# A change to a kernel

A Trainium2 kernel in raw Bass. Each change is traced through the code before it is run; then its result is given, and at the end why.

## The inputs

From the reference program:

~~~python
D_MODEL = 1024
BATCH = 1
SEQ = 512
DEPTH = 2
DEC_BATCH = 8
DEC_SEQ = 4
PAST_LEN = 4096
PAGE_SIZE = 128
N_EVEN = (DEPTH + 1) // 2
N_ODD = DEPTH // 2
N_VMIX = max(N_ODD - 1, 0)
MIX_A = D_MODEL // 2
H_A = 4
DV_A = MIX_A // H_A
DK_A = DV_A // 2
KA_DIM = H_A * DK_A
GK_RANK = 16
GK_NORM = 16.0
MIX_B = D_MODEL - MIX_A
H_B = 4
DV_B = MIX_B // H_B
N_B = 128
KB_DIM = H_B * N_B
SPLIT_SIZES = (KA_DIM, KA_DIM, MIX_A, MIX_A, GK_RANK, KB_DIM, KB_DIM, MIX_B, MIX_B)
IN_EVEN = sum(SPLIT_SIZES)
CHUNK = 64
LB_FLOOR = 1e-20
N_C = 64
H_C = D_MODEL // N_C
D_DECAY_LORA = 64
D_AAA_LORA = 64
D_MV_LORA = 32
D_GATE_LORA = 128
FFN_DIM = -(-8 * D_MODEL // (3 * 256)) * 256
PLE_DIM = 256
RMS_EPS = 1e-6
GN_EPS = 64e-5
kernel_name = 'gla_hgrn2_rwkv7_hybrid_step'
~~~

The reference program's inputs, by name, type and shape:

~~~text
x_prompt: float32 [1, 512, 1024]
x_sample: float32 [8, 4, 1024]
p_prompt: float32 [2, 1, 512, 256]
p_sample: float32 [2, 8, 4, 256]
state_gla: float32 [1, 8, 4, 64, 128]
state_hgrn: float32 [1, 8, 4, 128, 128]
state_rwkv: float32 [1, 8, 16, 64, 64]
state_shift: float32 [1, 8, 1024]
norm_mix: float32 [2, 1024]
norm_ffn: float32 [2, 1024]
norm_ple: float32 [2, 1024]
norm_final: float32 [1024]
w_in_even: float32 [1, 1024, 3600]
w_gk2: float32 [1, 16, 256]
b_gk: float32 [1, 256]
gla_norm: float32 [1, 128]
hgrn_gamma: float32 [1, 512]
hgrn_norm: float32 [1, 128]
w_out_even: float32 [1, 1024, 1024]
rw_mu: float32 [1, 6, 1024]
rw_wr: float32 [1, 1024, 1024]
rw_wk: float32 [1, 1024, 1024]
rw_wv: float32 [1, 1024, 1024]
rw_wo: float32 [1, 1024, 1024]
rw_w0: float32 [1, 1024]
rw_w1: float32 [1, 1024, 64]
rw_w2: float32 [1, 64, 1024]
rw_a0: float32 [1, 1024]
rw_a1: float32 [1, 1024, 64]
rw_a2: float32 [1, 64, 1024]
rw_v0: float32 [0, 1024]
rw_v1: float32 [0, 1024, 32]
rw_v2: float32 [0, 32, 1024]
rw_g1: float32 [1, 1024, 128]
rw_g2: float32 [1, 128, 1024]
rw_kk: float32 [1, 1024]
rw_ka: float32 [1, 1024]
rw_rk: float32 [1, 16, 64]
rw_lnw: float32 [1, 1024]
rw_lnb: float32 [1, 1024]
w_ffn_gate: float32 [2, 1024, 2816]
w_ffn_up: float32 [2, 1024, 2816]
w_ffn_down: float32 [2, 2816, 1024]
w_ple: float32 [2, 256, 1024]
w_ple_gate: float32 [2, 1024, 1024]
~~~

## The kernel

This version passes the check below. Parts that the changes do not touch are left out, as marked.

~~~python
from contextlib import ExitStack
import numpy as np
import concourse.bass as bass
from concourse import mybir
F32 = mybir.dt.float32
F32R = mybir.dt.float32r
ACT = mybir.ActivationFunctionType
ALU = mybir.AluOpType
ds = bass.ds
P = 128
D = 1024
KT = D // P
TP = 512
NB, ST = 8, 4
TS = NB * ST
T = TP + TS
TH = T // 2
# ... lines 18 to 21 left out
HA, DKA, HB, NBK, DV = 4, 64, 4, 128, 128
KTILES = HA * DKA // P + HB
# ... lines 24 to 28 left out
HC, NC = 16, 64
CO = 32
NCO = T // CO
GN_EPS = 64e-5
class Signal:
    def __init__(self, sem, name, seen, known):
        self.sem, self.name, self.seen, self.known, self.n = sem, name, seen, known, 0
    def done(self, step):
        self.n += 1
        assert (self.name, step) not in self.seen, (self.name, step)
        self.seen[self.name, step] = self.n
        return self.sem, 1
    def loaded(self, step):
        self.n += 16
        self.seen[self.name, step] = self.n
        return self.sem, 16
    def at(self, step):
        if self.known is not None:
            return self.sem, self.known[self.name, step]
        return self.sem, 1
# ... lines 49 to 51 left out
VCOL = {}
# ... lines 53 to 82 left out
def head_spread():
    return (np.arange(HC)[:, None] == np.arange(D)[None, :] // NC).astype(np.float32)
TABC = 1104
def trunk(nc, a, o, known, seen, stop=99):
    ctx = ExitStack()
    with ctx:
# ... lines 89 to 110 left out
        eps_rms, eps_gn, bias17 = eps[:, 0:1], eps[:, 1:2], eps[:, 2:3]
        tab = sb("tables", [P, TABC])
        MIXC = 30016
        mix_byte = (nc.sbuf_base + 31) // 32 * 32
        mix = sb("mix", [P, MIXC])
        ps = ctx.enter_context(nc.psum_tensor("ps", [P, 8, 512], F32))
        def col(name, i=0):
            half, at, _ = VCOL[name]
            return vec[:, half, at + i:at + i + 1]
# ... lines 120 to 122 left out
        mm_ok = [sem("productA"), sem("productB")]
        bank_free = [sem("banksA_read"), sem("banksB_read")]
# ... lines 125 to 163 left out
        used = {}
# ... lines 165 to 195 left out
        def act_head(act, name, s, i):
# ... lines 197 to 205 left out
        def ahead(split, eng, name, s, i, last):
            if not last:
                split(eng, name, s, i + 1)
                return
            at = order.index(name) + 1
            while at < len(order) and len(stages[order[at]][1]) <= s:
                at += 1
            if at < len(order):
                split(eng, order[at], s, 0)
# ... lines 215 to 242 left out
        def out2(s):
            return ps[:, 2 * s:2 * s + 2, 0:TH]
        def two(ap):
            return ap.rearrange("p (h t) -> p h t", h=2)
# ... lines 247 to 259 left out
        kk = cols(22 * T, KTILES, T)
# ... lines 261 to 268 left out
        sq = cols(34 * T, 2, T)
        rstd = cols(36 * T, 2, T)
        nrm = cols(38 * T, 2, T)
# ... lines 272 to 619 left out
        def dve_scores(dve):
# ... lines 621 to 623 left out
            def factors(n):
# ... lines 625 to 724 left out
        def pe_chunks(pe):
# ... lines 726 to 737 left out
            for c in range(NCE):
# ... lines 739 to 752 left out
                if c > 0:
                    even, odd = [0, 2], [1, 3]
                    for i, h in enumerate((even if r == 0 else odd) + [4, 5, 6, 7] + (odd if r == 0 else even)):
# ... lines 756 to 759 left out
                        mm = pe.matmul(ps[:, b0, h * CE:(h + 1) * CE], state[c % 2][r0:r0 + dk, kt, :],
                                       qq[r0:r0 + dk, kt, c * CE:(c + 1) * CE], start=False, stop=True,
                                       skip_group_check=True)
# ... lines 763 to 767 left out
            for kt in range(KTILES):
# ... lines 769 to 780 left out
                for h in heads_of[kt]:
# ... lines 782 to 786 left out
                    for b in range(NB):
                        mm = pe.matmul(ps[:, 3, h * TS + b * ST:h * TS + (b + 1) * ST], sst[kt][r0:r0 + dk, b, :],
                                       qq[r0:r0 + dk, kt, TP + b * ST:TP + (b + 1) * ST], start=False, stop=True,
                                       skip_group_check=True)
# ... lines 791 to 877 left out
        def act_gate(act):
            act.wait_ge(*E4.act.at("os"))
            act.activation(sq[:, 0, :], oT[:, 0, :], ACT.Square).then_inc(*E5.act.done("sq0"))
            for h in range(8):
# ... lines 882 to 889 left out
                act.activation(two(rstd[:, h % 2, :]), ps[:, 4 + 2 * (h % 2):6 + 2 * (h % 2), 0:TH], ACT.Ln,
                               bias=eps_rms, scale=1.0 / DV).then_inc(*E5.act.done(f"m{h}"))
# ... lines 892 to 975 left out
        def tail_of(i):
            S = Section(f"ple_in{i}")
            last = [(bank_free[s], used[f"up{i}0"][s]) for s in range(2)]
# ... lines 979 to 1014 left out
            def act_split(act):
                act.wait_ge(*S.dve.at("t4"))
                act.activation(ple[:, 0, :, :], pf, ACT.Copy).then_inc(*S.act.done("head"))
                act.wait_ge(*S.dma.at("p"))
                act.activation(plew[:, 0, :, :], plew_raw[:, :, :], ACT.Copy).then_inc(*S.act.done("wh"))
            def up(half):
# ... lines 1021 to 1024 left out
                def act_part(act):
                    def body(j, last):
                        act.wait_ge(mm_ok[0], used[name][0] + j + 1)
                        ahead(act_head, act, name, 0, j, last)
                        act.wait_ge(prod_ok, base + j)
                        act.activation(two(act_out), out2(0), ACT.Silu).then_inc(bank_free[0], 1)
                        act.wait_ge(bank_free[0], used[name][0] + j + 1)
                        act.sem_inc(silu_ok, 1)
                        act.wait_ge(mm_ok[1], used[name][1] + j + 1)
                        ahead(act_head, act, name, 1, j, last)
                        act.wait_ge(prod_ok, base + j + 1)
                        act.activation(hid[:, 0, ds(j, 1), :], prod.unsqueeze(1), ACT.Copy).then_inc(hhead_ok, 1)
                    each(act, FT, name, body)
                def dve_part(dve):
                    def body(j, last):
                        ahead(dve_rest, dve, name, 0, j, last)
                        dve.wait_ge(bank_free[0], used[name][0] + j + 1)
                        dve.wait_ge(mm_ok[1], used[name][1] + j + 1)
                        dve.wait_ge(hrest_ok, base + j)
                        dve.tensor_tensor(two(prod), two(act_out), out2(1), ALU.mult).then_inc(prod_ok, 1)
                        dve.wait_ge(prod_ok, base + j + 1)
                        dve.sem_inc(bank_free[1], 1)
                        ahead(dve_rest, dve, name, 1, j, last)
                        dve.wait_ge(hhead_ok, base + j + 1)
                        dve.tensor_tensor(hid[:, 1, ds(j, 1), :], prod.unsqueeze(1),
                                          hid[:, 0, ds(j, 1), :].bitcast(F32), ALU.subtract).then_inc(hrest_ok, 1)
# ... lines 1051 to 1074 left out
            def act_ple(act):
                for j, it, s in tiles:
                    act.wait_ge(mm_ok[s], used[name][s] + it + 1)
# ... lines 1078 to 1080 left out
                    act.activation(two(sig_out[:, s, :]), out2(s), ACT.Sigmoid).then_inc(bank_free[s], 1)
# ... lines 1082 to 1086 left out
            def dve_ple(dve):
                clear_sum(dve, norm_n)
                for j, it, s in tiles:
# ... lines 1090 to 1092 left out
                    dve.wait_ge(bank_free[s], used[name][s] + it + 1)
# ... lines 1094 to 1098 left out
                    dve.tensor_tensor(hT[:, j, :], hT[:, j, :], prod, ALU.add).then_inc(added_ok, 1)
# ... lines 1100 to 1104 left out
        def act_final(act):
            for j, (tt, half) in enumerate((t, k) for t in range(5) for k in range(2)):
                n = P if tt < 4 else TS
                act.wait_ge(*F.pe.at(f"t{j}"))
                act.activation(ytok[0:n, tt, half * 512:half * 512 + 512], ps[0:n, 4 + j % 4, :], ACT.Copy).then_inc(
                    *F.act.done(f"t{j}"))
        def pe_final(pe):
            pe.wait_ge(*norm_y.s.act.at("ln"))
            for j, (tt, half) in enumerate((t, k) for t in range(5) for k in range(2)):
                n = P if tt < 4 else TS
# ... lines 1115 to 1122 left out
        def pool_final(pool):
# ... lines 1124 to 1126 left out
            pool.wait_ge(*F.act.at("t9"))
            pool.dma_start(o["y_sample"].rearrange("b t d -> (b t) d"), ytok[0:TS, 4, :]).then_inc(out_sem, 16)
            pool.wait_ge(out_sem, 16 * OUTS)
            pool.wait_ge(prompt_out, 16 * KTILES)
            pool.wait_ge(gla_out, 16 * 4)
            pool.wait_ge(hgrn_out, 16 * 4)
        O0 = Section("odd_mix")
# ... lines 1134 to 1141 stand in the diff
        hs = mix[:, 0:8704].rearrange("p (i n v) -> p i n v", i=KT, n=NCO)[:, :, 0:NB, :]
        SC0 = 26112
        ymix = cols(SC0, 2, T)
        t1, t2, e1, e2 = (cols(SC0 + (2 + i) * T, T) for i in range(4))
        gs = cols(SC0 + 6 * T, T)
        omka = mix[:, SC0 + 7 * T:SC0 + 7 * T + KT]
        shT = mix[:, SC0 + 7 * T + 8:SC0 + 7 * T + 88]
        hst = mix[:, SC0:SC0 + 512].rearrange("p (i v) -> p i v", i=KT)
        rb_ = mix[:, SC0 + 512:SC0 + 1536].rearrange("p (g i v) -> p g i v", g=2, i=KT)
        lio = mix[:, SC0 + 1536:SC0 + 1536 + 1024]
        rts = mix[:, SC0 + 2560:SC0 + 3072].rearrange("p (i s t) -> p i s t", i=KT, s=2)
        wc = raw[:, :, D + TH:D + TH + 96].rearrange("p s (i n) -> p s i n", i=4)
# ... lines 1154 to 1162 left out
        resetO = tab[:, 0:T]
        s16 = tab[0:HC, 0:T]
        same = tab[:, 544:672]
        lvO = tab[:, 672:832].rearrange("p (l t) -> p l t", l=5)
        scm = tab[:, 832:960].rearrange("p (m t) -> p m t", m=2)
        hsel = tab[:, 960:1088].rearrange("p (k h) -> p k h", k=KT)
        batO = tab[:, 1088:1096]
        chunked = lambda ap: ap.rearrange("p (n t) -> p n t", t=CO)
        def act_mix(act):
            act.wait_ge(added_ok, 9)
            for i in range(2):
                act.wait_ge(mm_ok[i], used["rw_r"][i])
            act.dma_start(tab[:, 0:1096], a["odd_tables"]).then_inc(*O0.dma.loaded("tab"))
            act.dma_start(w1, a["rw_w1"][0].rearrange("(k p) n -> p k n", p=P)).then_inc(*O0.dma.loaded("w1"))
            act.dma_start(a1, a["rw_a1"][0].rearrange("(k p) n -> p k n", p=P)).then_inc(*O0.dma.loaded("a1"))
            act.dma_start(w2, a["rw_w2"][0]).then_inc(*O0.dma.loaded("w2"))
            act.dma_start(a2, a["rw_a2"][0]).then_inc(*O0.dma.loaded("all"))
        def act_mix2(act):
            act.wait_ge(*O0.pe.at(f"mix{KT - 1}"))
            act.activation(lw_.rearrange("p (h t) -> p h t", h=2), ps[0:64, 4:6, 0:TH], ACT.Tanh).then_inc(
                *O0.act.done("lw"))
            act.wait_ge(*O0.pe.at(f"mix{2 * KT - 1}"))
            act.activation(la_.rearrange("p (h t) -> p h t", h=2), ps[0:64, 6:8, 0:TH], ACT.Copy).then_inc(
                *O0.act.done("la"))
            for i in range(KT):
# ... lines 1188 to 1191 left out
                act.activation(two((t1, t2)[i % 2]), ps[:, b0:b0 + 2, 0:TH], ACT.Sigmoid, bias=col("rw_w0", i)).then_inc(
                    *O0.act.done(f"w{i}"))
                act.wait_ge(*O0.pe.at(f"a2{i}"))
                act.activation(two((e1, e2)[i % 2]), ps[:, 4 + b0:6 + b0, 0:TH], ACT.Sigmoid, bias=col("rw_a0", i)).then_inc(
                    *O0.act.done(f"a{i}"))
        def dve_mix(dve):
# ... lines 1198 to 1203 left out
            last = vec[:, 1, VCOL["state_shift"][1]:VCOL["state_shift"][1] + 64].rearrange("p (b k) -> p k b", k=KT)
            for k in range(KT):
                x4 = xn[:, k, TP:T].rearrange("p (b t) -> p b t", t=ST)
                d4 = dx[:, k, TP:T].rearrange("p (b t) -> p b t", t=ST)
                dve.tensor_tensor(d4[:, :, 1:ST], x4[:, :, 0:ST - 1], x4[:, :, 1:ST], ALU.subtract)
                dve.tensor_tensor(d4[:, :, 0], last[:, k, :], x4[:, :, 0], ALU.subtract)
                mm = dve.tensor_copy(shT[:, KT:KT + 64].rearrange("p (b k) -> p k b", k=KT)[:, k, :],
                                     x4[:, :, ST - 1])
            mm.then_inc(*O0.dve.done("dx"))
            dve.wait_ge(*O0.dve.at("dx"))
            dve.tensor_scalar(omka, vec[:, 1, VCOL["rw_ka"][1]:VCOL["rw_ka"][1] + KT], -1.0, 1.0, ALU.mult,
                              ALU.add).then_inc(*O0.dve.done("omka"))
            for m, name in ((1, "lw"), (4, "la")):
                for k in range(KT):
                    j = (0 if m == 1 else KT) + k
                    if j >= 2:
                        dve.wait_ge(*O0.pe.at(f"mix{j - 2}"))
                    dve.scalar_tensor_tensor(out=ymix[:, k % 2, :], in0=dx[:, k, :], scalar=col("rw_mu", 8 * m + k),
                                             in1=xn[:, k, :], op0=ALU.mult, op1=ALU.add).then_inc(
                        *O0.dve.done(f"mix{j}"))
            dve.wait_ge(*O0.pe.at("shift"))
            dve.tensor_copy(lioS, ps[0:72, 3, 0:P]).then_inc(*O0.dve.done("shift"))
# ... lines 1226 to 1240 stand in the diff
            for m, w in enumerate((w1, a1)):
                for k in range(KT):
                    j = m * KT + k
                    pe.wait_ge(*O0.dve.at(f"mix{j}"))
                    for h in range(2):
                        mm = pe.matmul(ps[0:64, 4 + 2 * m + h, 0:TH], w[:, k, :], ymix[:, k % 2, h * TH:(h + 1) * TH],
                                       start=k == 0, stop=k == KT - 1)
                    mm.then_inc(*O0.pe.done(f"mix{j}"))
            for s in range(2):
                pe.wait_ge(bank_free[s], used["rw_r"][s])
# ... lines 1251 to 1253 left out
            for i in range(KT):
# ... lines 1255 to 1257 left out
                for w, x, b, name in ((w2, lw_, b0, "w2"), (a2, la_, 4 + b0, "a2")):
                    for h in range(2):
                        mm = pe.matmul(ps[:, b + h, 0:TH], w[:, i * P:(i + 1) * P], x[:, h * TH:(h + 1) * TH],
# ... lines 1261 to 1271 left out
        def mixed(dve, name, k):
# ... lines 1273 to 1276 left out
            else:
                dve.wait_ge(*O0.pe.at(f"mix{2 * KT - 1}"))
            dve.scalar_tensor_tensor(out=ymixes[k % 3], in0=two(dx[:, k, :]),
                                     scalar=col("rw_mu", 8 * mixes[name] + k), in1=two(xn[:, k, :]), op0=ALU.mult,
                                     op1=ALU.add).then_inc(*O1.dve.done(f"{name}y{k}"))
        def dve_x(dve, name):
            for k in range(3):
                mixed(dve, name, k)
            for k in range(KT):
                dve.wait_ge(*O1.act.at(f"{name}h{k}"))
                dve.tensor_tensor(two(xl[:, k, :]), ymixes[k % 3], two(xh[:, k, :].bitcast(F32)),
                                  ALU.subtract).then_inc(*O1.dve.done(f"{name}l{k}"))
                if k + 3 < KT:
                    mixed(dve, name, k + 3)
        def act_x(act, name):
# ... lines 1292 to 1296 left out
            for k in range(KT):
                if at > 0 and k < KT - 1:
                    act.wait_ge(x_free, (KT - 1) * (at - 1) + k + 1)
                elif at > 0:
                    for s in range(2):
                        act.wait_ge(mm_ok[s], used[name][s])
                act.wait_ge(*O1.dve.at(f"{name}y{k}"))
                act.activation(two(xh[:, k, :]), ymixes[k % 3], ACT.Copy).then_inc(*O1.act.done(f"{name}h{k}"))
# ... lines 1305 to 1308 left out
        def units_of(name):
            n, units = stages[name]
            return [(i, s, len(units) * i + s, i == n - 1) for i in range(n) for s in range(len(units))]
        def plain(eng_split, name):
            def run(eng):
                for i, s, t, last in units_of(name):
                    eng.wait_ge(mm_ok[s], used[name][s] + i + 1)
                    ahead(eng_split, eng, name, s, i, last)
            return run
        def dve_r(dve):
            for i, s, t, last in units_of("rw_r"):
                if t == KT - 1:
                    dve_x(dve, "rw_k")
                dve.wait_ge(mm_ok[s], used["rw_r"][s] + i + 1)
                ahead(dve_rest, dve, "rw_r", s, i, last)
        def act_r(act):
            for i, s, t, last in units_of("rw_r"):
                if t == KT - 1:
# ... lines 1327 to 1337 stand in the diff
                    act_x(act, "rw_g1")
                act.wait_ge(mm_ok[s], used["rw_k"][s] + i + 1)
                ahead(act_head, act, "rw_k", s, i, last)
                if t == KT - 1:
# ... lines 1342 to 1360 stand in the diff
                if t == 0:
                    pe.wait_ge(*O0.act.at(f"a{KT - 1}"))
                else:
                    k_sums(pe, t - 1)
            pe_stage(pe, "rw_g1", x_ready("rw_g1"), freed=True)
            unit_products(pe, "rw_v", 0, 0, x_ready("rw_v"))
# ... lines 1367 to 1376 stand in the diff
                mm = pe.matmul(ps[0:HC, 6 + h, 0:TH], hsel[:, t, :], t2s[:, h * TH:(h + 1) * TH], start=t == 0,
                               stop=t == KT - 1)
            mm.then_inc(*O1.pe.done(f"s{t}"))
        t2s = ymix[:, 0, :]
        def dve_k(dve):
            for i, s, t, last in units_of("rw_k"):
                if t == KT - 1:
                    dve_x(dve, "rw_g1")
                dve.wait_ge(mm_ok[s], used["rw_k"][s] + i + 1)
                ahead(dve_rest, dve, "rw_k", s, i, last)
# ... lines 1387 to 1427 stand in the diff
                act.wait_ge(mm_ok[s], used["rw_g1"][s] + i + 1)
                ahead(act_head, act, "rw_g1", s, i, last)
                act.activation(two(gs), out2(s), ACT.Sigmoid).then_inc(bank_free[s], 1)
        def dve_v(dve):
            for i, s, t, last in units_of("rw_v"):
                dve.wait_ge(mm_ok[s], used["rw_v"][s] + i + 1)
                ahead(dve_rest, dve, "rw_v", s, i, last)
# ... lines 1435 to 1440 stand in the diff
            dict(tensor=pe_mix, scalar=act_mix2, vector=dve_mix, gpsimd=pool_shift),
# ... lines 1442 to 1448 stand in the diff
        slot_out = [sem("state_out_even"), sem("state_out_odd")]
        id32 = mix[:, SC0 + 3072:SC0 + 3072 + CO]
        g2, spread = mix[:, 21760:21760 + D], mix[0:HC, 21760 + D:21760 + 2 * D]
        heads2 = [(g, i) for i in range(KT) for g in range(2)]
        def quad_shape(q):
            return (list(range(4)), P, 2, P) if q < QUADS else ([0], 64, 1, TS)
# ... lines 1455 to 1460 left out
        def blocks(ap, q):
            js, pr, ncp, _ = quad_shape(q)
            return ap[0:pr, 0:256 * ncp].rearrange("p (c t) -> p c t", t=CO)
        def at_block(ap, tile, cp, i):
            c = (cp * KT + i) * CO
            return ap[32 * tile:32 * tile + 32, c:c + CO]
        vus = [vu, mix[:, 21760:23808].rearrange("p (c g i v) -> p c g i v", c=2, g=2, i=KT)]
# ... lines 1468 to 1491 left out
            return {"sc": lambda: f"sc{q}{x[0]}{x[1]}", "st": lambda: f"st{x}", "rts": lambda: "rts"}.get(
                kind, lambda: f"{kind}{q}{x}")()
        def taken(by, q, kind, x):
            return (O2.act if by == "act" else O2.dve).at(part_name(q, kind, x))
        def pe_prepare(pe, q):
            js, pr, ncp, nt = quad_shape(q)
# ... lines 1498 to 1504 stand in the diff
                out = ps[:, bank, :]
                if kind == "sc":
                    cp, g = x
                    for i in range(KT):
                        for par in range(min(2, len(js))):
                            n = 4 * q + 2 * cp + par
                            mm = pe.matmul(out[64 * par:64 * par + 64, i * 64:(i + 1) * 64],
                                           kb[64 * g:64 * g + 64, i, n, :, :], qr[64 * g:64 * g + 64, i, n, :, :],
# ... lines 1513 to 1516 left out
                elif kind == "kt":
                    n = 4 * q + 2 * (x // 2)
                    for i in range(4):
                        mm = pe.transpose(out[0:pr, i * P:(i + 1) * P], kb[:, 4 * (x % 2) + i, n:n + (pr // 64), :, :],
# ... lines 1521 to 1549 left out
        def act_prepare(act, q):
            js, pr, ncp, nt = quad_shape(q)
            for kind, x, by, bank in parts_of(q):
                if by == "act":
                    name = part_name(q, kind, x)
                    act.wait_ge(*O2.pe.at(name))
                    if kind == "vt":
                        for j in js:
                            act.activation(
                                vus[q % 2][64 * (j % 2):64 * (j % 2) + 32, j // 2, :, 0:4, :].rearrange("p g i v -> p i g v"),
                                ps[32 * j:32 * j + 32, bank, :].rearrange("p (i g v) -> p i g v", i=4, g=2),
                                ACT.Copy).then_inc(*O2.act.done(name if j == js[-1] else f"vt{q}_{j}"))
                    elif kind == "kt":
# ... lines 1563 to 1565 left out
                        act.activation(dst, ps[0:pr, bank, :].rearrange("p (i g c) -> p i g c", i=4, g=2),
                                       ACT.Copy).then_inc(*O2.act.done(name))
                    elif kind == "P":
                        act.activation(pp[0:pr, 0:256 * ncp], ps[0:pr, bank, 0:256 * ncp], ACT.Copy).then_inc(
                            *O2.act.done(name))
                    else:
                        act.activation(hs[:, :, x, :], ps[:, bank, :].rearrange("p (i v) -> p i v", i=KT),
                                       ACT.Copy).then_inc(*O2.act.done(name))
                yield
        def dve_prepare(dve, q):
# ... lines 1576 to 1586 left out
            for kind, x, by, bank in parts_of(q):
                if by == "dve":
                    name = part_name(q, kind, x)
                    dve.wait_ge(*O2.pe.at(name))
                    if kind == "sc":
# ... lines 1592 to 1595 left out
                        if x == (ncp - 1, 1):
# ... lines 1597 to 1608 left out
                            dve.tensor_tensor(blocks(xTq, q), id32[0:pr].unsqueeze(1).to_broadcast([pr, nb, CO]),
                                              blocks(bT, q), ALU.subtract).then_inc(*O2.dve.done(f"X{q}1"))
# ... lines 1611 to 1617 left out
                    elif kind == "X":
                        dve.tensor_tensor(xTq[0:pr, 0:32 * nb], xTq[0:pr, 0:32 * nb], ps[0:pr, bank, 0:32 * nb],
                                          ALU.subtract).then_inc(*O2.dve.done(name))
# ... lines 1621 to 1629 left out
        def next_level(dve, q, level):
# ... lines 1631 to 1633 left out
            dve.tensor_tensor(blocks(bT, q), blocks(aT, q),
                              lvO[0:pr, level - 1, :].unsqueeze(1).to_broadcast([pr, 8 * ncp, CO]), ALU.mult).then_inc(
# ... lines 1636 to 1639 left out
        def pe_chunk(pe, q, j, preparation):
# ... lines 1641 to 1693 left out
            for i in range(KT):
                for g in range(2):
                    mm = pe.matmul(ps[64 * g:64 * g + 64, 6, i * CO:(i + 1) * CO], vu[r, cp, g, i, :],
                                   sc[r, cp, g, i, CO:2 * CO], start=n == 0 and i == 0, stop=True,
                                   skip_group_check=True)
            mm.then_inc(*O2.pe.done(f"o{n}"))
            go_on(preparation, 2)
        def act_chunks_odd(act, q, preparation):
            vu = vus[q % 2]
            for j in quad_shape(q)[0]:
                n, rb, cp = 4 * q + j, 64 * (j % 2), j // 2
                act.wait_ge(*O2.pe.at(f"R{n}"))
                act.activation(rb_[rb:rb + 32, 0, :, :], ps[rb:rb + 32, 2, :].rearrange("p (i v) -> p i v", i=KT),
                               ACT.Copy).then_inc(*O2.act.done(f"R{n}"))
                go_on(preparation, 2)
                act.wait_ge(*O2.pe.at(f"U{n}"))
                act.activation(vu[rb + 32:rb + 64, cp, 0, :, :],
                               ps[rb + 32:rb + 64, 4, :].rearrange("p (i v) -> p i v", i=KT), ACT.Copy,
                               scale=-1.0).then_inc(*O2.act.done(f"U{n}"))
                go_on(preparation, 1)
                act.wait_ge(*O2.pe.at(f"o{n}"))
                act.activation(qr[:, :, n, 0, :], ps[:, 6, 0:256].rearrange("p (i t) -> p i t", i=KT),
                               ACT.Copy).then_inc(*O2.act.done(f"o{n}"))
                go_on(preparation, 2)
        def dve_chunks_odd(dve, q, preparation):
            vu = vus[q % 2]
            for j in quad_shape(q)[0]:
# ... lines 1721 to 1734 left out
                total = ps[:, 7, :].rearrange("p (i v) -> p i v", i=KT)
                if n > 0:
                    dve.tensor_tensor(hst, hst, total, ALU.add).then_inc(*O2.dve.done(f"h{n}"))
                    dve.wait_ge(*O2.dve.at(f"h{n}"))
                    total = hst
                by4 = lambda ap: ap.rearrange("p (s i) v -> p s i v", s=2)
                dve.tensor_tensor(by4(hst), by4(total), wc[:, :, :, n:n + 1].to_broadcast([P, 2, 4, NC]), ALU.mult).then_inc(
# ... lines 1742 to 1747 stand in the diff
                    pool.wait_ge(*O2.pe.at(f"st{b - 2}"))
                pool.dma_start(lio[64 * (b % 2):64 * (b % 2) + 64, :].rearrange("p (h k) -> p h k", h=HC),
                               a["state_rwkv"][0, b].rearrange("h v k -> v h k")).then_inc(slot_in[b % 2], 16)
        def pe_new_states(pe):
            for k, (g, i) in enumerate(heads2):
                bank = i % 2
                pe.wait_ge(*O2.dve.at(f"vx{k}"))
# ... lines 1755 to 1786 left out
        def new_state(dve, i):
            dve.wait_ge(*O2.pe.at(f"ns{2 * i + 1}"))
            h = hs[:, i, :, :]
            dve.tensor_tensor(h, h, ps[:, i % 2, :].rearrange("p (b v) -> p b v", b=NB), ALU.add).then_inc(
                *O2.dve.done(f"na{i}"))
            dve.wait_ge(*O2.dve.at(f"na{i}"))
            dve.tensor_tensor(h, h, wc[:, i // 4, i % 4, 16:24].unsqueeze(2).to_broadcast([P, NB, NC]), ALU.mult).then_inc(
                *O2.dve.done(f"ns{i}"))
        def state_rows(eng, signal, b):
# ... lines 1796 to 1803 left out
            if half == 0:
                eng.activation(dst, src, ACT.Copy).then_inc(*signal.done(f"so{b}"))
            else:
                eng.tensor_copy(dst, src).then_inc(*signal.done(f"so{b}"))
        def pool_out(pool):
            pool.wait_ge(*O2.pe.at(f"o{4 * QUADS - 1}"))
            pool.dma_start(g2, a["rw_g2"][0]).then_inc(*O3.dma.loaded("g2"))
            pool.dma_start(spread, a["head_spread"]).then_inc(*O3.dma.loaded("all"))
            for b in range(NB + 1):
# ... lines 1813 to 1815 left out
                pool.dma_start(dst.rearrange("h v k -> v h k"),
                               lio[64 * (b % 2):64 * (b % 2) + 64, :].rearrange("p (h k) -> p h k", h=HC)).then_inc(
                    slot_out[b % 2], 16)
        ot, xc, sqo, rso, bo = (cols(2 * D + 2 * T * i, 2, T) for i in range(5))
        gate_w = nc.alloc_sbuf_tensor_at("gate_w_split", [P, 2, D], F32R, offset=mix_byte)
        spread_r = nc.alloc_sbuf_tensor_at("head_spread_r", [P, D], F32R, offset=mix_byte + 4 * 7488)
        gate_x = nc.alloc_sbuf_tensor_at("gate_x_split", [P, 4, T], F32R, offset=mix_byte + 4 * 23808)
        gsh, gsl, s16h, s16l = gate_x[:, 0, :], gate_x[:, 1, :], gate_x[0:HC, 2, :], gate_x[0:HC, 3, :]
        def act_ogate(act):
            act.wait_ge(*O2.pe.at(f"so{NB}"))
            act.wait_ge(*O2.act.at(f"o{4 * QUADS}"))
# ... lines 1827 to 1833 stand in the diff
            act.activation(s16h, s16, ACT.Copy)
            act.activation(spread_r[0:HC, :], spread, ACT.Copy)
            act.activation(gsh, gs, ACT.Copy)
            act.activation(gate_w[:, 0, :], g2, ACT.Copy).then_inc(*O3.act.done("heads"))
            for i in range(-1, KT):
                if i + 1 < KT:
                    act.wait_ge(*O3.dve.at(f"xc{i + 1}"))
                    act.activation(sqo[:, (i + 1) % 2, :], xc[:, (i + 1) % 2, :], ACT.Square).then_inc(
                        *O3.act.done(f"sq{i + 1}"))
                    if i + 2 < KT:
                        outputs(i + 2)
                    rs = rso[:, (i + 1) % 2, :]
                    act.wait_ge(*O3.pe.at(f"var{i + 1}"))
                    act.activation(two(rs), ps[:, 6:8, 0:TH], ACT.Ln, bias=eps_gn, scale=1.0 / NC).then_inc(
                        *O3.act.done(f"ln{i + 1}"))
                    act.wait_ge(*O3.act.at(f"ln{i + 1}"))
                    act.activation(rs, rs, ACT.Exp, scale=-0.5).then_inc(*O3.act.done(f"rs{i + 1}"))
                if i >= 0:
                    gated_head(act, i)
        def gated_head(act, k):
            act.wait_ge(*O3.dve.at(f"y{k}"))
            act.activation(xh[:, k, :], bo[:, k % 2, :], ACT.Copy).then_inc(*O3.act.done(f"h{k}"))
        def pe_ogate(pe):
# ... lines 1857 to 1865 left out
            def variance(i):
                pe.wait_ge(*O3.act.at(f"sq{i}"))
                if i > 0:
                    pe.wait_ge(*O3.act.at(f"ln{i - 1}"))
# ... lines 1870 to 1894 left out
        def dve_ogate(dve):
# ... lines 1896 to 1898 left out
            dve.tensor_tensor(gate_w[:, 1, :], g2, gate_w[:, 0, :].bitcast(F32), ALU.subtract).then_inc(
                *O3.dve.done("rests"))
            def centred(i):
                dve.wait_ge(*O3.pe.at(f"mean{i}"))
                if i >= 2:
                    dve.wait_ge(*O3.dve.at(f"on{i - 2}"))
                    dve.wait_ge(*O3.act.at(f"sq{i - 2}"))
                dve.scalar_tensor_tensor(out=two(xc[:, i % 2, :]), in0=ps[:, 4:6, 0:TH], scalar=-1.0 / NC,
                                         in1=two(ot[:, i % 2, :]), op0=ALU.mult, op1=ALU.add).then_inc(
                    *O3.dve.done(f"xc{i}"))
            centred(0)
            for i in range(KT):
# ... lines 1911 to 1914 left out
                dve.tensor_tensor(two(y), ps[:, 0:2, 0:TH], two(vF[:, i, :]), ALU.mult).then_inc(
# ... lines 1916 to 1920 left out
                dve.wait_ge(*O3.act.at(f"rs{i}"))
# ... lines 1922 to 1924 left out
                dve.scalar_tensor_tensor(out=y, in0=x, scalar=col("rw_lnb", i), in1=y, op0=ALU.add,
                                         op1=ALU.add).then_inc(*O3.dve.done(f"on{i}"))
                dve.wait_ge(*O3.dve.at(f"on{i}"))
                dve.tensor_tensor(two(y), two(y), ps[:, 2:4, 0:TH], ALU.mult).then_inc(*O3.dve.done(f"y{i}"))
            gated_rest(dve, KT - 1)
        def gated_rest(dve, k):
            dve.wait_ge(*O3.act.at(f"h{k}"))
            dve.tensor_tensor(xl[:, k, :], bo[:, k % 2, :], xh[:, k, :].bitcast(F32), ALU.subtract).then_inc(
# ... lines 1933 to 2039 left out
~~~

## The check

Each version is built for the chip and then run in the instruction-level simulator with its race detector on. The run must end, and the outputs must be finite and agree with the reference within bounds. A version can fail by a data race, a semaphore race, a deadlock, NaN or inf, wrong values, a read of memory that it has not written, or a refusal by the build. The simulator fills memory that was never written with NaN and refuses most reads of bytes that still belong to an earlier tile.

## Change 1, to the kernel above

~~~diff
--- before.py
+++ after.py
@@ -1134,8 +1134,10 @@
         O1 = Section("odd_proj")
         O2 = Section("odd_quads")
         O3 = Section("odd_gate")
+        kbF = mix[:, 0:8704].rearrange("p (i s t) -> p i s t", i=KT, s=2)
+        qrF = mix[:, 8704:17408].rearrange("p (i s t) -> p i s t", i=KT, s=2)
         kb = mix[:, 0:8704].rearrange("p (i n s t) -> p i n s t", i=KT, n=NCO, s=2)
-        qr = mix[:, 8704:17408].rearrange("p (i n s t) -> p i n s t", i=KT, n=NCO, s=2)
+        qr = mix[:, 8704:17408].rearrange("p (i s n t) -> p i n s t", i=KT, n=NCO, s=2)
         vF = cols(17408, KT, T)
         dx = vF
         xn = cols(21760, KT, T)
@@ -1226,15 +1228,14 @@
             for i in range(KT):
                 t, u = (t1, t2)[i % 2], (e1, e2)[i % 2]
                 dve.wait_ge(*O0.act.at(f"w{i}"))
-                dve.tensor_scalar(qr[:, i, :, 0, :], chunked(t), -float(np.exp(-0.5)), None, ALU.mult).then_inc(
-                    *O0.dve.done(f"lw{i}"))
                 dve.tensor_scalar(t, t, -float(np.exp(-0.5)), None, ALU.mult).then_inc(*O0.dve.done(f"lt{i}"))
                 dve.wait_ge(*O0.dve.at(f"lt{i}"))
-                dve.tensor_tensor_scan(t, resetO, t, 0.0, ALU.mult, ALU.add).then_inc(*O0.dve.done(f"b{i}"))
+                dve.tensor_tensor_scan(qrF[:, i, 1, :], resetO, t, 0.0, ALU.mult, ALU.add).then_inc(
+                    *O0.dve.done(f"b{i}"))
                 dve.wait_ge(*O0.dve.at(f"b{i}"))
-                dve.tensor_copy(qr[:, i, :, 1, :], chunked(t))
+                dve.tensor_tensor(qrF[:, i, 0, :], qrF[:, i, 1, :], t, ALU.subtract)
                 dve.wait_ge(*O0.act.at(f"a{i}"))
-                dve.tensor_copy(kb[:, i, :, 0, :], chunked(u)).then_inc(*O0.dve.done(f"a{i}"))
+                dve.tensor_copy(kbF[:, i, 0, :], u).then_inc(*O0.dve.done(f"a{i}"))
         def pe_mix(pe):
             pe.wait_ge(*O0.dma.at("all"))
             pe.wait_ge(*norm_o.s.act.at("ln"))
@@ -1327,11 +1328,7 @@
                     act_x(act, "rw_k")
                 act.wait_ge(mm_ok[s], used["rw_r"][s] + i + 1)
                 ahead(act_head, act, "rw_r", s, i, last)
-                act.activation(kb[:, t, 0:8, 1, :], chunked(ps[:, 2 * s, 0:256]), ACT.Copy)
-                act.activation(kb[:, t, 8, 1, 0:16], ps[:, 2 * s, 256:272], ACT.Copy)
-                act.activation(kb[:, t, 8, 1, 16:32], ps[:, 2 * s + 1, 0:16], ACT.Copy)
-                act.activation(kb[:, t, 9:17, 1, :], chunked(ps[:, 2 * s + 1, 16:272]), ACT.Copy).then_inc(
-                    bank_free[s], 1)
+                act.activation(two(kbF[:, t, 1, :]), out2(s), ACT.Copy).then_inc(bank_free[s], 1)
         def act_k(act):
             for i, s, t, last in units_of("rw_k"):
                 if t == KT - 1:
@@ -1342,19 +1339,25 @@
                     act_g1(act)
                     act_x(act, "rw_v")
                 if t > 0:
+                    act.wait_ge(*O1.pe.at(f"nn{t - 1}"))
+                act.activation(two(e1), out2(s), ACT.Square, scale=col("rw_kk", t)).then_inc(*O1.act.done(f"sq{t}"))
+                if t > 0:
                     act.wait_ge(*O1.dve.at(f"end{t - 1}"))
-                act.activation(two(t1), out2(s), ACT.Copy, scale=col("rw_kk", t))
-                act.activation(two(e1), out2(s), ACT.Square, scale=col("rw_kk", t)).then_inc(*O1.act.done(f"sq{t}"))
-                act.wait_ge(*O1.dve.at(f"nn{t}"))
-                act.activation(e2, e2, ACT.Ln, scale=float(2.0 ** 17)).then_inc(*O1.act.done(f"ln{t}"))
-                act.wait_ge(*O1.act.at(f"ln{t}"))
-                act.activation(e2, e2, ACT.Exp, scale=-0.5, bias=bias17).then_inc(*O1.act.done(f"rs{t}"))
-                act.wait_ge(*O1.dve.at(f"d{t}"))
-                act.activation(e1, e1, ACT.Exp).then_inc(*O1.act.done(f"e1{t}"))
-                act.wait_ge(*O1.dve.at(f"kn{t}"))
-                act.activation(chunked(e2), qr[:, t, :, 1, :], ACT.Exp, scale=-1.0).then_inc(*O1.act.done(f"e2{t}"))
-                act.wait_ge(*O1.dve.at(f"kk{t}"))
-                act.activation(chunked(e1), qr[:, t, :, 1, :], ACT.Exp).then_inc(*O1.act.done(f"e3{t}"))
+                act.activation(two(t1), out2(s), ACT.Copy, scale=col("rw_kk", t)).then_inc(*O1.act.done(f"k{t}"))
+                act.activation(e2, qrF[:, t, 1, :], ACT.Exp, scale=-1.0).then_inc(*O1.act.done(f"e2{t}"))
+                act.activation(qrF[:, t, 1, :], qrF[:, t, 1, :], ACT.Exp)
+                act.activation(qrF[:, t, 0, :], qrF[:, t, 0, :], ACT.Exp).then_inc(*O1.act.done(f"e{t}"))
+                act.wait_ge(*O1.dve.at(f"be{t}"))
+                act.activation(kb[:, t, :, 0, :], chunked(t2), ACT.Copy).then_inc(*O1.act.done(f"k0{t}"))
+        def act_v(act):
+            for i, s, t, last in units_of("rw_v"):
+                act.wait_ge(mm_ok[s], used["rw_v"][s] + i + 1)
+                ahead(act_head, act, "rw_v", s, i, last)
+                if t == 1:
+                    act.wait_ge(*O1.dve.at("n16"))
+                    act.activation(n16, n16, ACT.Ln, scale=float(2.0 ** 17)).then_inc(*O1.act.done("ln"))
+                    act.wait_ge(*O1.act.at("ln"))
+                    act.activation(n16, n16, ACT.Exp, scale=-0.5, bias=bias17[0:HC]).then_inc(*O1.act.done("rs"))
         def pe_k(pe):
             for i, s, t, last in units_of("rw_k"):
                 unit_products(pe, "rw_k", i, s, x_ready("rw_k") if t == 0 else None, t == KT - 1)
@@ -1367,10 +1370,33 @@
             k_sums(pe, KT - 1)
             for i, s, t, last in units_of("rw_v")[1:]:
                 unit_products(pe, "rw_v", i, s)
+                if t >= 2:
+                    spread_norm(pe, t - 2)
+            for t in range(KT - 2, KT):
+                spread_norm(pe, t)
+            for t in range(KT):
+                mm = pe.matmul(ps[:, 7, t * TS:(t + 1) * TS], spread_n[:, t * P:(t + 1) * P], n16[:, TP:T],
+                               start=t == 0, stop=t == KT - 1, skip_group_check=True)
+            mm.then_inc(*O1.pe.done("sps"))
+        n16 = e1[0:HC, :]
+        spread_n = mix[0:HC, SC0 + 2 * T:SC0 + 2 * T + D]
+        def spread_norm(pe, t):
+            if t == 0:
+                pe.wait_ge(*O1.act.at("rs"))
+                pe.wait_ge(*O1.dma.at("spread"))
+            if t >= 3:
+                pe.wait_ge(*O1.dve.at(f"nm{t - 3}"))
+            pe.matmul(ps[:, 4 + t % 3, :], spread_n[:, t * P:(t + 1) * P], n16[:, 0:TP], start=True, stop=True).then_inc(
+                *O1.pe.done(f"sp{t}"))
+        def pool_spread(pool):
+            pool.wait_ge(*O1.dve.at(f"end{KT - 1}"))
+            pool.wait_ge(*O1.act.at(f"k0{KT - 1}"))
+            pool.dma_start(spread_n, a["head_spread"]).then_inc(*O1.dma.loaded("spread"))
         def k_sums(pe, t):
             pe.wait_ge(*O1.act.at(f"sq{t}"))
             for h in range(2):
-                mm = pe.matmul(ps[:, 4 + h, 0:TH], same, e1[:, h * TH:(h + 1) * TH], start=True, stop=True)
+                mm = pe.matmul(ps[0:HC, 4 + h, 0:TH], hsel[:, t, :], e1[:, h * TH:(h + 1) * TH], start=t == 0,
+                               stop=t == KT - 1)
             mm.then_inc(*O1.pe.done(f"nn{t}"))
             pe.wait_ge(*O1.dve.at(f"s{t}"))
             for h in range(2):
@@ -1387,41 +1413,35 @@
                 if t == KT - 1:
                     plain(dve_rest, "rw_g1")(dve)
                     dve_x(dve, "rw_v")
-                dve.wait_ge(*O1.pe.at(f"nn{t}"))
-                dve.tensor_scalar(two(e2), ps[:, 4:6, 0:TH], 1e-24, None, ALU.max).then_inc(*O1.dve.done(f"nn{t}"))
-                dve.tensor_tensor(chunked(e1), qr[:, t, :, 1, :], qr[:, t, :, 0, :], ALU.subtract).then_inc(
-                    *O1.dve.done(f"d{t}"))
-                dve.tensor_scalar(chunked(t2), kb[:, t, :, 0, :], col("rw_ka", t), omka[:, t:t + 1], ALU.mult,
+                if t > 0:
+                    dve.wait_ge(*O1.act.at(f"k0{t - 1}"))
+                dve.tensor_scalar(t2, kbF[:, t, 0, :], col("rw_ka", t), omka[:, t:t + 1], ALU.mult,
                                   ALU.add).then_inc(*O1.dve.done(f"f{t}"))
                 dve.wait_ge(*O1.dve.at(f"f{t}"))
+                dve.wait_ge(*O1.act.at(f"k{t}"))
                 dve.tensor_tensor(two(t2), two(t2), out2(s), ALU.mult).then_inc(*O1.dve.done(f"kp{t}"))
                 dve.wait_ge(*O1.dve.at(f"kp{t}"))
-                dve.wait_ge(*O1.act.at(f"sq{t}"))
                 dve.sem_inc(bank_free[s], 1)
                 if t > 0:
                     dve.wait_ge(*O1.pe.at(f"s{t - 1}"))
-                dve.scalar_tensor_tensor(out=chunked(t2s), in0=chunked(t2), scalar=col("rw_rk", t),
-                                         in1=kb[:, t, :, 1, :], op0=ALU.mult, op1=ALU.mult).then_inc(
-                    *O1.dve.done(f"s{t}"))
-                dve.wait_ge(*O1.act.at(f"rs{t}"))
-                dve.tensor_tensor(t1, t1, e2, ALU.mult).then_inc(*O1.dve.done(f"kn{t}"))
-                dve.wait_ge(*O1.act.at(f"e1{t}"))
-                dve.wait_ge(*O1.dve.at(f"kn{t}"))
-                dve.tensor_tensor(qr[:, t, :, 0, :], chunked(t1), chunked(e1), ALU.mult).then_inc(
-                    *O1.dve.done(f"kk{t}"))
-                dve.tensor_tensor(chunked(t1), chunked(t1), kb[:, t, :, 0, :], ALU.mult).then_inc(
-                    *O1.dve.done(f"be{t}"))
-                dve.wait_ge(*O1.act.at(f"e3{t}"))
+                dve.scalar_tensor_tensor(out=t2s, in0=t2, scalar=col("rw_rk", t), in1=kbF[:, t, 1, :], op0=ALU.mult,
+                                         op1=ALU.mult).then_inc(*O1.dve.done(f"s{t}"))
+                dve.wait_ge(*O1.act.at(f"e{t}"))
+                grown = qrF[:, t, 1, :]
+                dve.tensor_copy(wc[:, t // 4, t % 4, 0:16], chunked(grown)[:, 0:16, CO - 1])
+                dve.tensor_copy(wc[:, t // 4, t % 4, 16:24], grown[:, TP:T].rearrange("p (b t) -> p b t", t=ST)[:, :, ST - 1]
+                                ).then_inc(*O1.dve.done(f"wc{t}"))
+                dve.wait_ge(*O1.dve.at(f"s{t}"))
+                dve.tensor_tensor(t2, t2, e2, ALU.mult).then_inc(*O1.dve.done(f"k0{t}"))
+                dve.wait_ge(*O1.dve.at(f"wc{t}"))
+                dve.tensor_tensor(grown, kbF[:, t, 1, :], grown, ALU.mult)
+                dve.wait_ge(*O1.dve.at(f"k0{t}"))
+                dve.tensor_tensor(e2, kbF[:, t, 0, :], e2, ALU.mult).then_inc(*O1.dve.done(f"be{t}"))
+                dve.tensor_tensor(qrF[:, t, 0, :], t1, qrF[:, t, 0, :], ALU.mult)
                 dve.wait_ge(*O1.dve.at(f"be{t}"))
-                dve.tensor_tensor(qr[:, t, :, 1, :], kb[:, t, :, 1, :], chunked(e1), ALU.mult).then_inc(
-                    *O1.dve.done(f"r{t}"))
-                dve.tensor_copy(wc[:, t // 4, t % 4, 0:16], chunked(e1)[:, 0:16, CO - 1])
-                dve.tensor_copy(wc[:, t // 4, t % 4, 16:24], e1[:, TP:T].rearrange("p (b t) -> p b t", t=ST)[:, :, ST - 1])
-                dve.tensor_tensor(kb[:, t, :, 0, :], chunked(t2), chunked(e2), ALU.mult)
-                dve.wait_ge(*O1.dve.at(f"r{t}"))
-                dve.tensor_tensor(kb[:, t, :, 1, :], chunked(t1), chunked(e2), ALU.mult).then_inc(
-                    *O1.dve.done(f"end{t}"))
+                dve.tensor_tensor(kb[:, t, :, 1, :], chunked(t1), chunked(e2), ALU.mult).then_inc(*O1.dve.done(f"end{t}"))
             dve.wait_ge(*O1.pe.at(f"s{KT - 1}"))
+            dve.tensor_scalar(two(n16), ps[0:HC, 4:6, 0:TH], 1e-24, None, ALU.max).then_inc(*O1.dve.done("n16"))
             dve.tensor_copy(two(s16), ps[0:HC, 6:8, 0:TH]).then_inc(*O1.dve.done("s16"))
         def act_g1(act):
             for i, s, t, last in units_of("rw_g1"):
@@ -1435,6 +1455,20 @@
                 if t == 0:
                     dve.wait_ge(*O1.dve.at(f"rw_vl{KT - 1}"))
                 dve.tensor_copy(two(vF[:, t, :]), out2(s)).then_inc(bank_free[s], 1)
+                if t >= 2:
+                    normed(dve, t - 2)
+            for t in range(KT - 2, KT):
+                normed(dve, t)
+            dve.wait_ge(*O1.pe.at("sps"))
+            tails = ps[:, 7, 0:KT * TS].rearrange("p (i t) -> p i t", i=KT)
+            dve.tensor_tensor(qrF[:, :, 0, TP:T], qrF[:, :, 0, TP:T], tails, ALU.mult)
+            dve.tensor_tensor(kb[:, :, NCO - 1, 1, :], kb[:, :, NCO - 1, 1, :], tails, ALU.mult).then_inc(*O1.dve.done("nrm"))
+        def normed(dve, t):
+            dve.wait_ge(*O1.pe.at(f"sp{t}"))
+            dve.tensor_tensor(qrF[:, t, 0, 0:TP], qrF[:, t, 0, 0:TP], ps[:, 4 + t % 3, :], ALU.mult)
+            factors = ps[:, 4 + t % 3, :].rearrange("p (n t) -> p n t", t=CO)
+            dve.tensor_tensor(kb[:, t, 0:NCO - 1, 1, :], kb[:, t, 0:NCO - 1, 1, :], factors, ALU.mult).then_inc(
+                *O1.dve.done(f"nm{t}"))
         odd_parts = [
             dict(scalar=act_mix),
             norm_part(norm_o),
@@ -1442,7 +1476,7 @@
             dict(tensor=lambda e: pe_stage(e, "rw_r", x_ready("rw_r"), freed=True),
                  scalar=lambda e: (act_x(e, "rw_r"), act_r(e)), vector=lambda e: (dve_x(e, "rw_r"), dve_r(e))),
             dict(tensor=pe_k, scalar=act_k, vector=dve_k),
-            dict(scalar=plain(act_head, "rw_v"), vector=dve_v),
+            dict(scalar=act_v, vector=dve_v, gpsimd=pool_spread),
         ]
         QUADS = TP // P
         slot_in = [sem("state_in_even"), sem("state_in_odd")]
@@ -1498,7 +1532,7 @@
             if q == 0:
                 for s in range(2):
                     pe.wait_ge(bank_free[s], used["rw_o"][s])
-                pe.wait_ge(*O1.dve.at("s16"))
+                pe.wait_ge(*O1.dve.at("nrm"))
             for kind, x, by, bank in parts_of(q):
                 if bank in read_by:
                     pe.wait_ge(*read_by[bank]())
@@ -1742,6 +1776,7 @@
                     *O2.dve.done(f"H{n}"))
                 go_on(preparation, 2)
         def pool_states(pool):
+            pool.wait_ge(*O1.pe.at("sps"))
             pool.wait_ge(*O1.dve.at("s16"))
             for b in range(NB):
                 if b >= 2:
@@ -1827,7 +1862,7 @@
             def outputs(i):
                 if i >= 2:
                     act.wait_ge(*O3.dve.at(f"xc{i - 2}"))
-                act.activation(chunked(ot[:, i % 2, :]), qr[:, i, :, 0, :], ACT.Copy).then_inc(*O3.act.done(f"o{i}"))
+                act.activation(ot[:, i % 2, :], qrF[:, i, 0, :], ACT.Copy).then_inc(*O3.act.done(f"o{i}"))
             outputs(0)
             act.wait_ge(*O3.dma.at("all"))
             act.wait_ge(*O1.dve.at("s16"))
~~~

### Trace

1. Hunks in order.
- Views: `kbF`, `qrF` are added. `qr` changes from (i n s t) to (i s n t); `kb` stays interleaved.
- `dve_mix`: the `lw` write goes. The scan writes `qrF[:, i, 1]`, a subtract writes `qrF[:, i, 0]`, and `u` goes to `kbF[:, i, 0]`.
- `act_r`: one copy to `kbF[:, t, 1]`.
- `act_k`: new order and names; `act_v` is new.
- PE: `k_sums` accumulates in banks 4 and 5 with `hsel`; `spread_norm` uses banks 4 to 6; the tails use bank 7; `pool_spread` loads `spread_n`.
- `dve_k` is rewritten; `normed` and the tails are added to `dve_v`.
- Parts, and waits in `pe_prepare` (`nrm`) and `pool_states` (`sps`).
- `outputs` reads `qrF`.

2. Views. Per i there are 1088 columns. `qrF` puts s=0 at 0..543 and s=1 at 544..1087; `qr` (i s n t) puts chunk n of s at 544s+32n, so the two agree. `kb` puts chunk n, s at 64n+32s, so `kbF` and `kb` permute the same bytes. Every `kbF[:, t]` read must therefore precede the final `kb[:, t]` writes; step 5 checks this. The matmul operand `qr[64g.., i, n, :, :]` has steps 544 and 1 in the free dimensions, with partitions in dim 0 only, which is legal.

3. `dve_mix`. For i=0, `lt0` is waited before the scan and `b0` before the subtract, which computes b minus t, the exclusive sum. The subtract has no increment, but `a0` follows on the same queue. Can ScalarE refill t1 for i=2 too early? The deciding wait is in left-out lines 1188 to 1191. The old code also read `t` after `b{i}`, in the removed `tensor_copy`, so a wait no later than `b` would already have left that read exposed. Whether those lines name `lw` is not visible.

4. `act_k`, t=0: the square goes to e1 (`sq0`), the scaled copy to t1 (`k0`), Exp(-b) to e2, both exponentials run in place on `qrF`, then `e0`; after `be0` comes `k00`. Names: `k{t}` gives k0..k7 and `k0{t}` gives k00..k07, with no clash under the assert in `done`; DVE's `k0{t}` belongs to another Signal. At t=1 the square waits for `nn0` (PE has read e1), and the t1 and e2 writes wait for `end0` (DVE has read both). Both hold.

5. `dve_k`, t=0: f, kp (after `k0`), s, wc (after `e0`), t2 times e2, r times grown, `be`, the slot-0 product, `end`. ScalarE's `kb[:, t, :, 0, :]` write waits for `be{t}`; `kbF` is read by f, s, grown and be, all at or before be on a strict FIFO queue. DVE's `kb[:, t, :, 1, :]` write also waits for `be{t}`. The two writes are disjoint (s=0, s=1). Before f1 overwrites t2, `k0{t - 1}` of ScalarE is waited. `wc{t}` is waited before grown is overwritten, and DVE's `k0{t}` before e2 is.

PSUM: kp reads `out2(s)` only after `k{t}`, which follows the square on ScalarE, so the two readers never share a bank at once; dropping the `sq` wait loses nothing. `bank_free` follows kp.

6. Cycle test at t=7. PE does unit 7, `k_sums(6)` (needs sq6 and s6, both already possible), the g1 stage, rw_v unit 0, then `k_sums(7)`. ScalarE does g1 and `act_x` for rw_v, then waits `nn6`, which PE finished before g1. DVE does g1 and `dve_x`, waits `k06`, whose only need was `be6`, then `k7`, which needs `end6`. No ring appears.

7. Does `dve_x` at t=7 write buffers still in use? `ymixes` is defined in a left-out line. If one were t2 or e2, ScalarE's `k06` read of t2, or its e2 write at t=7, would meet it; no printed line says so. This stays the unseen point.

8. Norm sums. Banks 4 and 5, rows 0..15: `start=t == 0`, seven more additions, one row per head, other heads adding zero. Between them PE writes banks 0 to 3 (`out2`) and the `s` group in 6 and 7, so no start clears another group in the same bank. The Trainium skill's PSUM page says `first_mm` clears a whole bank per quadrant; these groups sit in separate banks. After `s7`, which follows nn7, DVE writes `n16` into e1 rows 0..15; nn7's read of e1 is done by then. `two(n16)` is [16, 2, 272] and matches the input.

9. `act_v`: at t=1 it waits `n16`, applies Ln, waits, then Exp with `bias17[0:HC]`, 16 partitions to match. DVE posts n16 at the end of `dve_k`, needing only `s7`, which PE issues before rw_v unit 1.

10. `spread_n` covers SC0+1088..2111, that is, t1 and most of t2; e1 begins at SC0+2176, so `n16` is clear. `pool_spread` waits `end7` (last t1 read) and ScalarE's `k07` (last t2 read). Only rows 0..15 are written, and only those are read, with K=16.

11. `spread_norm` banks: sp0 into 4, sp1 into 5, sp2 into 6, sp3 into 4 after `nm0`. Banks 4 and 5 were read by the n16 instruction, which precedes `rs`. Bank 6 was read by the `s16` copy: is sp2 after it? PE issues sp2 after rw_v unit 4; units from 2 on reuse banks that `dve_v`'s copies release, and those copies follow s16 on DVE. The wait itself, inside `unit_products`, is left out, but later `nm` waits cannot replace it; for bank reuse some such wait must exist. Bank 7 comes later still.

Pairing: PE's sp3 at t=5 needs nm0, which DVE reaches at t=2 after sp0. The last, sp7, needs nm4, reached by DVE at t=6. No cycle.

12. Tails: eight 32-column products in bank 7. Only t=0 has `start`, so its bits are cleared and the others overwrite disjoint columns on the same 128 partitions. The DVE products take one PSUM input, shapes [128, 8, 32]. `normed` covers tokens 0..511 and chunks 0..15; the tail is chunk 16. Every element of qr slot 0 and kb slot 1 is scaled once, matching the old kn factor; kb slot 0 and qr slot 1 take none, as before.

13. Handover. PE waits `nrm`, which follows all DVE reads of banks 4 to 7 and all kb and qr writes; ScalarE's `k07` is ordered through the `spread` load that PE waited on. `lio` at SC0+1536..2559 overlaps spread_n and n16; `pool_states` waits `sps`, after PE's last read of both. `rb_` and `rts` are overwritten only behind PE products issued later. `outputs` reads slot 0, where `o{n}` is written through the matching `qr`.

14. Weighing. No printed line yields a fault. The riskiest new access is the load of `spread_n` over t1 and t2, closed by `pool.wait_ge(*O1.act.at(f"k0{KT - 1}"))` together with the `end` wait. What remains is the unseen `ymixes` and left-out waits, which could give a race. The forecast is a pass.

Verdict before the run: it passes the check (chance of passing: 77 in 100).

### Result

The version passed the check. It also gave the right result on a Trainium2 chip.

## Why change 1 passed

A near version failed with a data race:

~~~text
RaceCondition: Single-core race (core 0)
WRITE(mix) without proper synchronization with prior op READ(mix) which is Activation instruction #508, but this WRITE is only synchronized with Activation instructions through #507. The current op is SDMA packets on SWDGE queue 0 (qPoolDynamic) engines 0,1,2,3,4,5,6,7,8,9,10,11,12,13,14,15 (#18 on engine 0).
Prior Instruction I-14955 : ACT Activation wait:S[odd_proj_dve]>=119 out=[dt.float32@mix_set+7616:[[30016, 128], [64, 17], [1, 32]]] in=[dt.float32@mix_set+27744:[[30016, 128], [1, 544]], 0, 1, 0] func=ActivationFunctionType.Copy  update:S[odd_proj_act]++1
[cut]
~~~

From that version to this one:

~~~diff
--- before.py
+++ after.py
@@ -1391,4 +1391,5 @@
         def pool_spread(pool):
             pool.wait_ge(*O1.dve.at(f"end{KT - 1}"))
+            pool.wait_ge(*O1.act.at(f"k0{KT - 1}"))
             pool.dma_start(spread_n, a["head_spread"]).then_inc(*O1.dma.loaded("spread"))
         def k_sums(pe, t):
~~~

The easiest place to break was the load in `pool_spread`. `spread_n` starts at SC0 + 2T = 27200 and runs 1024 columns to 28223 on rows 0..15, over all of t1 (27200..27743) and 480 columns of t2 (27744..28287).

T2's last reader is not DVE but ScalarE: `act.activation(kb[:, t, :, 0, :], chunked(t2), ACT.Copy)`, which increments `k07` at t = 7. It waits for `be7`. DVE's `end7` product also waits for `be7`, and DVE waits for no `k07`, so `end7` says nothing about that copy. `pool.wait_ge(*O1.act.at(f"k0{KT - 1}"))` closes it.

The near version differs by that line alone. Its message names the pair: I-14955, a Copy reading 544 columns at 27744 (t2) and writing at 7616 = 7 x 1088 (`kb` for t = 7, slot 0), against a write by a DMA on SWDGE queue 0. ScalarE was covered through #507, likely the `e7` activation that DVE waits for, and the unprotected one is #508.

The deciding rule is the message's: a write must be ordered after an earlier read of the same bytes. PE's product waits for the load, and `nrm` follows `sps`, so the same wait also puts the `kb` slot 0 copy before `pe_prepare`.

The trace in hindsight. Step 10 decided it, and step 14 named the same access and line; the near run confirms both. One step is false. Step 9 says DVE posts n16 "needing only `s7`": `dve.wait_ge(*O1.act.at(f"e{t}"))` at t = 7 stands before it on the same queue, after the increment of DVE's `s7`, so n16 needs `e7` too; no cycle follows, as `e7` precedes `act_v`.

Steps 3, 7 and 11 rested on left-out lines: the refill of t1, the place of `ymixes`, the wait in `unit_products`. The checker's pass shows no race there in the simulator; the right result on the chip does not by itself prove those orders.

To carry over. When a DMA is added into scratch that two engines read, list the last reader on each engine and check for a wait on each; one engine's final increment covers another's read only if that engine waited for it, directly or through a chain of waits.
